# A change to a kernel

A Trainium2 kernel in raw Bass. Each change is traced through the code before it is run; then its result is given, and at the end why.

## The inputs

From the reference program:

~~~python
D_MODEL = 1024
BATCH = 1
SEQ = 256
DEPTH = 2
HEAD_DIM = 64
N_HEADS = 4
MIX_WIDTH = N_HEADS * HEAD_DIM
N_BRANCH = 4
NORM_EPS = 1e-6
MASK_VALUE = -1e30
SB_QBLOCK = 128
RWKV_DECAY_LORA = 64
RWKV_AAA_LORA = 64
RWKV_MV_LORA = 32
RWKV_GATE_LORA = 128
RWKV_GN_EPS = 64e-5
MOBA_BLOCK = 256
MOBA_TOPK = 3
MOBA_QCHUNK = 32
ROPE_THETA = 500000.0
ROPE_DIM = HEAD_DIM // 4
HGRN_CHUNK = 16
D_FF = -(-(8 * D_MODEL) // (3 * 256)) * 256
SB_COLS = 3 * MIX_WIDTH
RWKV_COLS = 3 * MIX_WIDTH + RWKV_DECAY_LORA + RWKV_AAA_LORA + RWKV_GATE_LORA
MOBA_COLS = 3 * MIX_WIDTH
HGRN_COLS = 4 * MIX_WIDTH
SB_OFF = 0
RWKV_OFF = SB_OFF + SB_COLS
MOBA_OFF = RWKV_OFF + RWKV_COLS
HGRN_OFF = MOBA_OFF + MOBA_COLS
GATE_OFF = HGRN_OFF + HGRN_COLS
IN_COLS = GATE_OFF + N_BRANCH * D_MODEL
DEPTH_2 = 1
GRID_W = 64
CTX_LEN = 256
MLA_HEADS = 8
QK_NOPE = 128
QK_ROPE = 64
V_DIM = 128
Q_LORA = 384
KV_LORA = 256
ROPE_BASE = 10000.0
ROPE_PAIRS = QK_ROPE // 4
Q_BLOCK = 128
ML_HEADS = 4
def setup_inputs(seed=0):
    out = dict(first_inputs(seed))
    for name, value in second_inputs(seed + 1).items():
        if name != "x":
            out[name + "_2"] = value
    return out
def setup_inputs(seed=0):
    import zlib
    import numpy as np
    out = dict(_drawn_inputs(seed))
    spreads = {}
    factors = {'rwkv_k_k': 5.491,
     'rwkv_gn_w': 5.96,
     'rwkv_gn_b': 6.034,
     'rwkv_v0': 5.82,
     'hgrn_gn_g': 6.109,
     'final_g': 2.674,
     'ctx_2': 3.308,
     'b_mod_2': 3.99,
     'norm1_2': 8.0,
     'q_norm_2': 8.0,
     'w_uq_2': 3.894,
     'kv_norm_2': 8.0,
     'conv_b_2': 8.0,
     'ml_norm_2': 8.0,
     'ml_skip_2': 8.0,
     'norm2_2': 8.0,
     'final_norm_2': 2.803}
    for name, (base, spread) in spreads.items():
        noise = np.random.default_rng([zlib.crc32(name.encode()), seed]).standard_normal(out[name].shape)
        drawn = base * np.exp(spread * noise) if base else spread * noise
        out[name] = jnp.asarray(drawn.astype(out[name].dtype))
    for name, factor in factors.items():
        out[name] = (out[name] * factor).astype(out[name].dtype)
    return out
~~~

## The kernel

This version passes the check below. Parts that the changes do not touch are left out, as marked.

~~~python
from contextlib import ExitStack
import numpy as np
import concourse.bass as bass
from concourse import mybir
ALU = mybir.AluOpType
ACT = mybir.ActivationFunctionType
F32 = mybir.dt.float32
I32 = mybir.dt.int32
U32 = mybir.dt.uint32
AX = mybir.AxisListType.X
L = 2
DFF = 2816
# ... lines 13 to 20 left out
NSLOT = 3
# ... lines 22 to 24 left out
def constants():
# ... lines 26 to 53 left out
    ch = np.arange(128) % 64
# ... lines 55 to 82 left out
    misc = np.zeros((128, 32), np.float32)
# ... lines 84 to 101 left out
        arrays.append(np.ascontiguousarray(np.concatenate([parts[k] for k in names], 1)))
# ... lines 103 to 121 left out
class Line:
# ... lines 123 to 129 left out
    def mark(self, *names):
        for name in names:
            assert not self.final or self.table[name] == (self.sem, self.n), name
            self.table[name] = (self.sem, self.n)
    def wait_ge(self, *names):
        for name in names:
            if name is None or (not self.final and name not in self.table):
                continue
            self.wait_at(*self.table[name])
# ... lines 139 to 145 left out
    def tt(self, out, x, y, op):
        self.own()
        return self.e.tensor_tensor(out, x, y, op)
    def ts(self, out, x, s1, op0, s2=None, op1=None):
        self.own()
        if s2 is None:
            return self.e.tensor_scalar(out, x, s1, None, op0)
        return self.e.tensor_scalar(out, x, s1, s2, op0, op1)
    def stt(self, out, x, s, y, op0, op1):
        self.own()
        return self.e.scalar_tensor_tensor(out=out, in0=x, scalar=s, in1=y, op0=op0, op1=op1)
# ... lines 157 to 159 left out
    def recip(self, out, x):
        self.own()
        return self.e.reciprocal(out, x)
# ... lines 163 to 168 left out
    def act(self, out, x, f, scale=1.0, bias=None, accum=None):
        self.own()
        kw = {}
        if bias is not None:
            kw["bias"] = bias
        if accum is not None:
            kw["accum_out"] = accum
        return self.e.activation(out, x, f, scale=scale, **kw)
# ... lines 177 to 185 left out
    def then_inc(self, sem, n):
        return self
class Counter:
    def wait_ge(self, sem, value):
        return Counted()
    def matmul(self, *a, **k):
        return Counted()
# ... lines 193 to 213 left out
        for _ in range(n):
# ... lines 215 to 218 left out
def build(nc, a, outs, coff, ooff, ocols):
    with ExitStack() as ctx:
# ... lines 221 to 224 left out
        s_slot = [sem(f"s_slot{i}_landed") for i in range(NSLOT + MORE + LOWER)]
# ... lines 226 to 235 left out
        banks = [ctx.enter_context(nc.psum_tensor(f"ps{i}", [128, 512], F32)) for i in range(8)]
# ... lines 237 to 278 left out
        misc = lambda i: c("misc")[:, i:i + 1]
        flat = lambda z: z.rearrange("p a b -> p (a b)")
# ... lines 281 to 324 left out
        mark = place["top"]
# ... lines 326 to 356 left out
        R.S = alloc(2, 2, 64)
# ... lines 358 to 455 left out
        E = Space()
        E.h2 = alloc(8, 256)
        E.h2t = halves(flat(E.h2))
        E.xs = alloc(8, 128)
        E.sq = flat(E.xs).rearrange("p (a n) -> p a n", a=4)
        E.lg = alloc(2, 16)
        E.rsc = alloc(2)
        E.aff = alloc(2, 16)
        E.rs = alloc(2, 3)
        E.sr = alloc(2, 4)
        E.gg = alloc(8)
        assert place["top"] <= LOW - LOWER * SLOT
        place["top"] = LOW
        E.bi = alloc(2, 512)
        E.Sm = alloc(2, 512)
        E.hid = alloc(2, 512)
        assert place["top"] <= ARENA - MORE * SLOT
        crow = flat(cc)
        top16 = flat(E.hid)
        E.at = halves(top16[:, 0:512])
        E.mx, E.ixu, E.ixf = (top16[:, 512 + 32 * i:544 + 32 * i] for i in range(3))
        E.SG = halves(low[:, top_2 - 256:top_2 + 768])
# ... lines 478 to 484 stand in the diff
        ps = lambda name: banks[bank_of.get(name, 0)][:, :]
        wslot = lambda name: slots[slot_of.get(name, 0)]
        IN1 = [("hq", 2560, 512, "cccc"), ("hg", 3072, 512, "01cc"), ("sq", 0, 512, "cccc"), ("sv", 512, 256, "01"),
               ("mq", 1792, 512, "cccc"), ("mv", 2304, 256, "01")]
        gate_col = lambda n, ch: 3584 + 1024 * n + 512 * ch
        at_ = lambda hd, t: 4 * (hd % 2) + 2 * (hd // 2) + t
# ... lines 491 to 502 left out
        FJOBS += [("d", (half, kc), k0) for half in range(2) for kc in range(3) for k0 in range(0, 8 if kc < 2 else 6, 4)]
# ... lines 504 to 509 left out
        TJOBS = []
        for nm, c0, w, N in IN2:
# ... lines 512 to 520 left out
        V_ORDER = [1, 0, 3, 2]
# ... lines 522 to 530 left out
        def sync_program(S):
            turn = {"n": 0}
            held, landed = {}, {}
            def load(name, *pieces, at=None):
# ... lines 535 to 538 left out
                S.wait_ge(held.get(i))
                for view, src in pieces:
                    S.e.dma_start(view(slots[i]), src).then_inc(s_slot[i], 16)
# ... lines 542 to 545 left out
            def columns(name, view, k, c0, w):
                load(name, (lambda t: t[:, 0:k * w], view[:, k * c0:k * (c0 + w)]))
# ... lines 548 to 568 left out
            S.e.dma_start(col[:, :], a["cols"]).then_inc(s_first, 16)
            S.e.dma_start(flat(x), a["x"]).then_inc(s_first, 16)
            for l in range(L):
                for c0, w in RP_LOADS:
                    columns(f"{l}w{c0}", a["w_in"][l], 8, c0, w)
                    if l == 0 and c0 == RP_LOADS[0][0]:
                        S.e.dma_start(cst0[:, :], a["cst0"]).then_inc(s_cst0, 16)
                if l == 0:
                    S.e.dma_start(early, a["early"]).then_inc(s_par, 16)
                    S.e.dma_start(late, a["late"]).then_inc(s_par, 16)
# ... lines 579 to 585 left out
                for _ in mods:
# ... lines 587 to 589 left out
                for half in range(2):
                    columns(f"{l}o{half}", a["w_out"][l], 8, 512 * half, 512)
                for j in FJOBS:
                    if j[0] == "f" and j[2] == 0:
                        load(fname(l, j), (lambda t: t, a["w_ffn_up"][l, j[1]]))
                    if j[0] == "d" and j[2] == 0:
                        half, kc = j[1]
                        nk = 8 if kc < 2 else 6
                        load(fname(l, j), (lambda t: t[:, 0:nk * 512],
                                           a["w_ffn_down"][l, half, :, 4096 * kc:4096 * kc + 512 * nk]))
            for nm, c0, w, N in IN2:
                for s0 in range(0, w, 512):
                    columns(f"t{nm}{s0}", a["w_in_2"], 8, c0 + s0, min(512, w - s0))
            for ch in range(2):
                columns(f"uq{ch}", a["w_uq_2"], 3, 768 * ch, 768)
            load("qkblk", (lambda t: t[:, 0:2048], a["qk_blocks"]))
            for ch in range(2):
# ... lines 607 to 628 stand in the diff
            turn = {"m": 0, "p": 0, "f": 0, "w": 0}
            pool = {"m": [0, 1, 2, 3, 4], "p": [5, 6, 7], "f": list(range(8)), "w": list(range(8))}
            freed = {}
            ident, ones = c("ident"), c("ones")
            def take_bank(i, made, release):
                PE.wait_ge(freed.get(i))
                bank_of[made] = i
                freed[i] = release
                return banks[i]
            def take(kind, made, release):
                which = pool[kind]
                turn[kind] += 1
                return take_bank(which[(turn[kind] - 1) % len(which)], made, release)
# ... lines 642 to 652 left out
            def units(l, nm, c0, w, parts):
                wt = halves(wslot(f"{l}w{c0}")[:, 0:8 * w], 8)
# ... lines 655 to 677 left out
            def modulation(l):
                PE.wait_ge("cc")
                for g3 in MOD_PARTS[l]:
                    b = take_bank(5, f"mod{g3}.ps", f"mod{g3}.row")
                    for kq in range(4):
# ... lines 683 to 688 left out
                        ins.then_inc(*PE(f"mod{g3}{kq}.used"))
# ... lines 690 to 697 left out
            def rwkv(l):
# ... lines 699 to 728 left out
                one(b[:, :], c("blk"), flat(R.t1)).then_inc(*PE(f"{l}kn.ps"))
# ... lines 730 to 732 left out
                one(b[:, :], c("blk"), flat(R.t1)).then_inc(*PE(f"{l}bo.ps"))
# ... lines 734 to 791 left out
                for t in range(2):
                    if t:
                        PE.wait_ge(f"{l}S")
# ... lines 795 to 821 left out
                    if t == 0:
# ... lines 823 to 828 left out
                        ins.then_inc(*PE(f"{l}S.ps"))
# ... lines 830 to 837 left out
            def stick(l):
# ... lines 839 to 841 left out
                for pr in range(2):
                    hds = (2 * pr, 2 * pr + 1)
                    bs = {hd: take("m", f"{l}sz{hd}.ps", f"{l}lk{hd}") for hd in hds}
                    for hd in hds:
                        one(bs[hd][:, 0:256], kh(hd)[:, 0:128], qh(hd))
                    for hd in hds:
                        one(bs[hd][:, 256:384], kh(hd)[:, 128:256], qh(hd)[:, 128:256]).then_inc(*PE(f"{l}sz{hd}.ps"))
# ... lines 849 to 852 left out
                for pr in range(2):
                    hds = (2 * pr, 2 * pr + 1)
                    bs = {hd: take("m", f"{l}sa{hd}.ps", f"{l}sa{hd}") for hd in hds}
# ... lines 856 to 878 left out
            def moba(l):
# ... lines 880 to 887 left out
                for pr in range(2):
                    hds = (2 * pr, 2 * pr + 1)
                    PE.wait_ge(f"{l}mqk")
                    bs = {hd: take("m", f"{l}ms{hd}.ps", f"{l}mp{hd}") for hd in hds}
# ... lines 892 to 895 left out
                    for hd in hds:
                        PE.e.matmul(bs[hd][:, 0:128], ident, ng, start=False, stop=False)
                        PE.e.matmul(bs[hd][:, 256:384], ident, ng, start=False, stop=True).then_inc(*PE(f"{l}ms{hd}.ps"))
# ... lines 899 to 915 left out
            def hgrn(l):
                bs = [take("m", f"{l}hs{n}.ps", f"{l}hs{n}") for n in range(2)]
# ... lines 918 to 925 left out
                for lev in range(8):
                    bs = [take("m", f"{l}hl{lev}{n}.ps", f"{l}hl{lev}{n}") for n in range(2)]
# ... lines 928 to 974 left out
            def ffn(l):
                turn["f"], turn["m"] = 0, 4
                for m, j in enumerate(FJOBS):
# ... lines 978 to 997 left out
                    else:
                        half, kc = j[1]
                        k0 = 8 * kc + j[2]
                        if k0 == 0:
                            bs = [take_bank(4 * half + i, f"{l}dn{half}{i}.ps", f"{l}x{4 * half + i}") for i in range(4)]
                        for i in range(4):
# ... lines 1004 to 1009 left out
                            if k0 + kn == 22:
                                ins.then_inc(*PE(f"{l}dn{half}{i}.ps"))
# ... lines 1012 to 1014 left out
            for l in range(L):
                pool["m"], pool["p"] = [0, 1, 2, 3, 4], [5, 6, 7]
                rw = rwkv(l)
                for n, i in enumerate(RP):
                    c0, w = next(z for z in RP_LOADS if z[0] <= 768 + 128 * i)
                    ld = f"{l}w{c0}"
# ... lines 1021 to 1025 left out
                    PE.wait_ge(ld)
# ... lines 1027 to 1053 left out
                for half in range(2):
                    w = halves(wslot(f"{l}o{half}")[:, 0:4096], 8)
                    for m in range(4):
                        i = 4 * half + m
                        PE.wait_ge(f"{l}o{half}")
# ... lines 1059 to 1066 left out
            def columns_of(m, part):
                nm, ld, z, o, n, N, end = TJOBS[m]
# ... lines 1069 to 1118 left out
            for j in range(2):
                PE.wait_ge(f"qp{2 * j + 1}0")
                b = take("m", f"qr{j}.ps", f"qr{j}")
                one(b[:, :], c("arot"), flat(T.qpe[:, 2 * j:2 * j + 2, :])).then_inc(*PE(f"qr{j}.ps"))
# ... lines 1123 to 1173 left out
            def stats():
# ... lines 1175 to 1202 left out
                for y, nm, read in ((1, "bf", "lg"), (0, "bi", "gr")):
                    b = take_bank(7, f"{nm}.ps", read)
                    for d in range(2):
                        order = [0, 1, 2, 3] if d == 0 else V_ORDER
# ... lines 1207 to 1225 left out
                one(b[:, 0:32], c("flip"), flat(T.XT[:, 1, :, :])).then_inc(*PE("gn.ps"))
# ... lines 1227 to 1286 left out
            PE.wait_ge("to0")
            bs = [take_bank(i, f"tx{i}.ps", f"x2{i}") for i in range(4)]
# ... lines 1289 to 1297 left out
            PE.wait_ge("to1")
# ... lines 1299 to 1323 left out
            for hh in range(2):
                for t in range(2):
                    b = take_bank(2 * t + hh, f"h2{t}{hh}.ps", f"h2{t}{hh}")
                    transposes([(b[:, 128 * i:128 * i + 128], E.h2[:, 4 * hh + i, 128 * t:128 * t + 128])
                                for i in range(4)]).then_inc(*PE(f"h2{t}{hh}.ps"))
# ... lines 1329 to 1356 left out
            def residual(t, hh):
                for i in range(4):
                    PE.e.matmul(banks[4 + 2 * t + hh][:, 128 * i:128 * i + 128], x[:, 4 * hh + i, 128 * t:128 * t + 128],
# ... lines 1360 to 1365 left out
            between = {(0, "gate", i): (lambda i=i: first_tokens(i + 2)) for i in range(6)}
            between[0, "gate", 6] = slots_of_tokens
            for z in range(2):
                between[0, "up", 4 + z] = lambda z=z: turned_weights(z)
                between[0, "up", 6 + z] = lambda z=z: row("g2b", 6 + z, z, lambda i: mod[:, 40 + i, 0:1])
                for g_ in range(3):
                    between[g_, "down", z] = lambda g_=g_, z=z: tokens_of(g_ + 1, z)
                between[3, "down", z] = lambda z=z: row("fb", z, z, lambda i: pc("final_norm_2", i))
                for t in range(2):
                    between[1, "gate", 1 + 2 * t + z] = lambda t=t, z=z: residual(t, z)
            def stream(g_, nm, lhs, bs):
                for k in range(8):
                    w = wslot(f"e{g_}{nm}{k}").rearrange("p (e n) -> p e n", e=4)
                    PE.wait_ge(f"e{g_}{nm}{k}", f"xs0{k}" if (g_, nm) == (0, "gate") else None)
                    for ch in range(2):
                        for e_ in range(4):
                            ins = PE.e.matmul(bs[ch][32 * e_:32 * e_ + 32, :], lhs(k, e_),
                                              w[:, e_, 512 * ch:512 * ch + 512], start=k == 0, stop=k == 7)
                    ins.then_inc(*PE(f"e{g_}{nm}{k}.used"))
                    if (g_, nm, k) in between:
# ... lines 1386 to 1399 stand in the diff
                mine = lambda k, e_: E.xs[:, k, 32 * e_:32 * e_ + 32]
                if g_:
                    PE.wait_ge(f"xg{g_}1")
                bs = [take_bank(ch, f"eg{g_}{ch}.ps", f"eg{g_}{ch}") for ch in range(2)]
                stream(g_, "gate", mine, bs)
                bs = [take_bank(2 + ch, f"eu{g_}{ch}.ps", f"eu{g_}{ch}") for ch in range(2)]
                stream(g_, "up", mine, bs)
                PE.wait_ge(f"eu{g_}1")
                for ch in range(2):
                    b = take_bank(ch, f"et{g_}{ch}.ps", f"et{g_}{ch}")
                    transposes([(b[:, 128 * i:128 * i + 128], E.hid[:, ch, 128 * i:128 * i + 128])
# ... lines 1411 to 1418 stand in the diff
                return A.act(out, z, Copy)
            def squares(name, sq, src, D):
                A.act(sq, src, ACT.Square, scale=float(D) ** -0.5).then_inc(*A(f"{name}.sq"))
            def inverse_root(name, rs, eps=misc(1)):
                A.wait_ge(f"{name}.ss")
                A.act(rs, ps(f"{name}.ss")[:, 0:rs.shape[1]], Ln, bias=eps).then_inc(*A(f"{name}.ln"))
                A.act(rs, rs, Exp, scale=-0.5).then_inc(*A(f"{name}.rs"))
            def evict(l, nm, i, out, f=Copy, scale=1.0, bias=None, name=None):
                A.wait_ge(f"{l}{nm}{i}.ps")
                A.act(out, ps(f"{l}{nm}{i}.ps")[:, 0:256], f, scale=scale, bias=bias).then_inc(
# ... lines 1429 to 1473 left out
            def rwkv(l):
# ... lines 1475 to 1479 left out
                for i in range(2):
                    A.act(R.av[:, i, :], ps(f"{l}av.ps")[:, 256 * i:256 * i + 256], Tanh, scale=0.5,
                          bias=ha0[:, l, i:i + 1]).then_inc(*A())
# ... lines 1483 to 1489 left out
                if l:
                    yield
                    A.wait_ge(f"{l}vg.ps")
                    for i in range(2):
                        A.act(R.vg[:, i, :], ps(f"{l}vg.ps")[:, 256 * i:256 * i + 256], Tanh, scale=0.5,
                              bias=hv0[:, i:i + 1]).then_inc(*A())
# ... lines 1496 to 1520 left out
                A.act(R.st[:, 1, :], R.st[:, 1, :], Ln, scale=1.0 / 64, bias=misc(2)).then_inc(*A())
# ... lines 1522 to 1524 left out
            def stick(l):
# ... lines 1526 to 1531 left out
                A.act(K.az, K.az, Ln, bias=misc(0)).then_inc(*A(f"{l}az"))
# ... lines 1533 to 1555 left out
            def hgrn(l):
                yield from none(9)
                A.wait_ge(f"{l}hvar")
                A.act(H.st[:, 1, :], H.st[:, 1, :], Ln, scale=1.0 / 64, bias=misc(1)).then_inc(*A())
# ... lines 1560 to 1562 left out
            def split(l, m):
                j = FJOBS[m]
                A.wait_ge(fname(l, j), f"{l}s{m - 3}.used" if m > 2 else None)
                high_part(f"{l}sh{m}", F.buf[m % 3][:, 0, 0:fwidth(j)],
                          wslot(fname(l, j))[:, foff(j):foff(j) + fwidth(j)])
            def split2(m):
                nm, ld, z, o, n, N, end = TJOBS[m]
                A.wait_ge(ld, tused(m - 3))
                high_part(f"tsh{m}", tbuf(m)[:, 0, 0:8 * n], wslot(ld)[:, 2048 * z:2048 * z + 8 * n])
            def context(m):
# ... lines 1573 to 1577 left out
                if 26 <= m < 30:
                    for i in (2 * m - 52, 2 * m - 51):
                        A.wait_ge(f"cn.t{i}")
                        A.act(fr(T.hc[:, 0, 0, i, :]), T.ymla[:, i, :], ACT.Identity, bias=mod[:, i, 1:2]).then_inc(
# ... lines 1582 to 1604 left out
            def begin(l, i, name):
                A.wait_ge(name)
                A.act(B.xg[:, i, :], x[:, i, :], Copy, scale=pc(("norm1_g", l), i)).then_inc(*A(f"{l}xg{i}"))
                A.act(B.gates[:, i, :], x[:, i, :], ACT.Square, scale=1.0 / 32).then_inc(*A())
            A.wait_at(s_first, 32)
            for l in range(L):
                if l == 0:
                    for i in range(4, 8):
                        A.act(B.xg[:, i, :], x[:, i, :], Copy, scale=pc(("norm1_g", 0), i)).then_inc(*A(f"0xg{i}"))
# ... lines 1614 to 1630 left out
                if l == 1:
                    A.e.dma_start(flat(T.ctxT), a["ctx"]).then_inc(s_ctx, 16)
# ... lines 1633 to 1636 left out
                for i in range(8):
                    A.wait_ge(f"{l}xo{i}")
                    A.act(fr(F.hh[:, i, :]), x[:, i, :], Copy, scale=pc(("norm2_g", l), i)).then_inc(*A(f"{l}n2.hi{i}"))
# ... lines 1640 to 1652 left out
            for i in range(8):
                A.wait_ge(f"ln.t{i}")
                A.act(fr(T.hc[:, 1, 0, i, :]), T.ymla[:, i, :], ACT.Identity, bias=mod[:, i, 0:1]).then_inc(*A())
                A.act(T.hx[:, i, :], T.ymla[:, i, :], ACT.Identity, bias=mod[:, i, 0:1]).then_inc(*A(f"hx{i}"))
            inverse_root("fin", T.rs1)
            def xm_out(lo):
                for i in (lo, lo + 1):
                    A.wait_ge(f"xm{i}.ps", "gate_rows.used")
# ... lines 1661 to 1685 left out
            for h in range(2):
                A.wait_ge(f"qk{h}.ps")
                A.act(T.qk[:, 4 * h:4 * h + 4, :], v4(ps(f"qk{h}.ps")), Copy, scale=1.0 / 16).then_inc(*A(f"qk{h}"))
# ... lines 1689 to 1732 left out
            def stats():
# ... lines 1734 to 1738 left out
                A.act(s0, s0, Ln, bias=misc(0)[0:64]).then_inc(*A("lsig"))
# ... lines 1740 to 1754 left out
            for i in range(8):
                A.act(T.xs[:, i, :], T.xc[:, i, 256:512], Copy, scale=pc("ml_skip_2", i)).then_inc(*A(f"xs_{i}"))
# ... lines 1757 to 1761 left out
            def cell(d, q):
                for hd in (q, q + 2):
# ... lines 1764 to 1768 left out
                    for s4 in range(4):
                        A.act(T.AE[d, q][:, s4, :], ps(f"mb{d}{hd}.ps")[:, 0:256], ACT.Relu,
                              bias=stat(d, "g", s4)[:, hd:hd + 1]).then_inc(*A())
# ... lines 1772 to 1783 left out
            A.act(T.ss, T.ss, Ln, scale=1.0 / 256, bias=misc(1)).then_inc(*A())
# ... lines 1785 to 1792 left out
            for i in range(8):
                A.wait_ge(f"x2{i}", "gg")
                A.act(E.h2[:, i, :], x[:, i, :], Copy, scale=E.gg[:, i:i + 1]).then_inc(*A(f"z{i}.x"))
            A.wait_ge("tok.ss")
            A.act(E.rsc, ps("tok.ss")[:, 0:2], ACT.Sqrt, scale=1.0 / 1024, bias=misc(1)).then_inc(*A("tok.sqrt"))
# ... lines 1798 to 1800 left out
            for t in range(2):
                for hh in range(2):
                    A.wait_ge("h210.ps" if (t, hh) == (0, 0) else "h201.ps" if t == 0 else "h211.ps")
                    A.act(E.h2t[:, t, 512 * hh:512 * hh + 512], ps(f"h2{t}{hh}.ps"), Copy,
                          scale=E.rsc[:, t:t + 1]).then_inc(*A(f"h2{t}{hh}"))
            def slots_out(i, z):
                return A.act(E.xs[:, i, :], z, ACT.Identity, bias=mod[:, 24 + i, 0:1])
# ... lines 1808 to 1810 left out
            for g_ in range(4):
                A.wait_ge(f"e{g_}gate7.used", "bi2")
                for ch in range(2):
                    A.act(E.hid[:, ch, :], ps(f"eg{g_}{ch}.ps"), ACT.Silu).then_inc(*A(f"eg{g_}{ch}"))
# ... lines 1815 to 1821 left out
                for h in range(2):
                    if g_ < 3:
                        A.wait_ge(f"xg{g_ + 1}{h}.ps")
                        for i in range(4):
                            ins = slots_out(4 * h + i, ps(f"xg{g_ + 1}{h}.ps")[:, 128 * i:128 * i + 128])
                            ins.then_inc(*(A(f"xg{g_ + 1}{h}") if i == 3 else A()))
                    else:
# ... lines 1829 to 1841 stand in the diff
                V.wait_ge(f"{name}.rs")
                for i in range(n):
                    V.stt(dst[:, i, :], src[:, i, :], gcol[:, i:i + 1], rs, mul, mul).then_inc(*V())
                    if shift is not None:
                        V.ts(dst[:, i, :], dst[:, i, :], g2[:, i:i + 1], mul, shift[:, i:i + 1], add).then_inc(*V())
                    V.mark(f"{name}.h{i}")
                V.mark(f"{name}.out")
            def one_plus_inverse(z, name=None):
                V.ts(z, z, 1.0, add).then_inc(*V())
                V.recip(z, z).then_inc(*V(name) if name else V())
# ... lines 1852 to 1858 left out
            def none(n):
                for _ in range(n):
                    yield
            def input_unit(l, nm, i):
                if nm == "hg" and i > 1:
                    hg = B.hg[:, i - 2, :]
                    V.wait_ge(f"{l}hg{i}.th")
                    V.stt(hg, hg, 1.0, ps(f"{l}hg{i}.ps")[:, 0:256], add, mul).then_inc(*V(f"{l}hg{i}.out"))
# ... lines 1867 to 1894 left out
            def rwkv(l):
# ... lines 1896 to 1904 left out
                else:
# ... lines 1906 to 1911 left out
                    V.stt(R.dv, R.vg, 1.0, R.dv, add, mul).then_inc(*V())
                    V.stt(R.v, R.dv, 0.5, R.v, mul, add).then_inc(*V(f"{l}v"))
# ... lines 1914 to 1924 left out
                for i in range(2):
                    V.stt(R.t1[:, i, :], R.r[:, i, :], pc(("rwkv_r_k", l), i), R.k[:, i, :], mul, mul).then_inc(*V())
# ... lines 1927 to 1933 left out
                V.recip(R.em, chk(R.ee)[:, :, :, 0]).then_inc(*V())
                for i in range(2):
                    V.stt(R.AR[:, i, :, 0, :], chk(R.kk)[:, i], -1.0, chk(R.ee)[:, i], mul, mul).then_inc(*V())
# ... lines 1937 to 1970 left out
                for t in range(2):
# ... lines 1972 to 1982 left out
                    if t == 0:
                        V.wait_ge(f"{l}S.ps")
                        for i in range(2):
                            V.ts(R.S[:, 0, i, :], ps(f"{l}S.ps")[:, 64 * i:64 * i + 64], R.ec[:, i, 127:128],
                                 mul).then_inc(*V())
                            V.ts(R.S[:, 1, i, :], R.S[:, 0, i, :], R.em[:, i, 1:2], mul).then_inc(*V())
# ... lines 1989 to 2019 left out
            def moba(l):
# ... lines 2021 to 2027 left out
                for pr in range(2):
# ... lines 2029 to 2035 left out
                    for hd in hds:
                        V.wait_ge(f"{l}mp{hd}")
                        V.recip(M.st[:, hd, :, 0:1], M.st[:, hd, :, 2:3]).then_inc(*V())
# ... lines 2039 to 2087 left out
            def branch(l, n, buf, between=None):
                for mm in range(4):
# ... lines 2090 to 2093 left out
                    if n == 1:
                        V.stt(B.mg[:, two, :], B.mg[:, two, :], 1.0, b, add, mul).then_inc(*V(f"{l}b{n}{mm}"))
                    else:
                        V.stt(B.tm, buf[:, two, :], 1.0, b, add, mul).then_inc(*V(f"{l}b{n}{mm}"))
# ... lines 2098 to 2102 left out
            def split(l, m):
                j = FJOBS[m]
                w_ = fwidth(j)
                V.wait_ge(f"{l}sh{m}", f"{l}s{m - 3}.used" if m > 2 else None)
# ... lines 2107 to 2110 left out
            def split2(m):
                nm, ld, z, o, n, N, end = TJOBS[m]
# ... lines 2113 to 2116 left out
            def context(m):
# ... lines 2118 to 2140 left out
                if 26 <= m < 30:
                    V.wait_ge("cn.rs")
                    for i in (2 * m - 52, 2 * m - 51):
                        V.stt(T.ymla[:, i, :], T.ctxT[:, i, :], gain_c[:, i:i + 1], T.crs, mul, mul).then_inc(
# ... lines 2145 to 2154 left out
            def ffn(l):
# ... lines 2156 to 2174 left out
                for m, j in enumerate(FJOBS):
# ... lines 2176 to 2185 left out
                    if j[0] == "d" and j[1][1] == 2 and j[2] == 4:
                        half = j[1][0]
                        for i in range(4):
                            V.wait_ge(f"{l}dn{half}{i}.ps")
                            xi = x[:, 4 * half + i, :]
                            V.tt(xi, xi, ps(f"{l}dn{half}{i}.ps")[:, 0:256], add).then_inc(*V(f"{l}x{4 * half + i}"))
                            if l == 1:
                                V.stt(fin_sq[:, 4 * half + i, :], xi, z_col[:, 4 * half + i:4 * half + i + 1], xi, mul,
                                      mul).then_inc(*V("z1.sq") if half and i == 3 else V())
# ... lines 2195 to 2210 left out
            for l in range(L):
# ... lines 2212 to 2218 left out
                for n, i in enumerate(RP):
                    V.stt(B.h[:, n, :], x[:, n, :], pc(("norm1_g", l), n), B.rs, mul, mul).then_inc(*V(f"{l}h{n}"))
# ... lines 2221 to 2223 left out
                    V.stt(R.p[:, i, :], R.p[:, i, :], pc(("rwkv_mu", l), i), R.rp[:, i, 1:257], mul, add).then_inc(
# ... lines 2225 to 2262 left out
                for i in range(8):
                    V.wait_ge(f"{l}xo{i}.ps")
                    V.stt(x[:, i, :], ps(f"{l}xo{i}.ps")[:, 0:256], 0.5, x[:, i, :], mul, add).then_inc(*V(f"{l}xo{i}"))
                    V.wait_ge(f"{l}n2.hi{i}")
                    V.stt(fr(F.hl[:, i, :]), x[:, i, :], pc(("norm2_g", l), i), F.hh[:, i, :], mul, sub).then_inc(
# ... lines 2268 to 2276 left out
            for i in range(8):
                V.stt(T.ymla[:, i, :], x[:, i, :], gain_x[:, i:i + 1], T.R, mul, mul).then_inc(*V(f"ln.t{i}"))
# ... lines 2279 to 2283 left out
            def conv(lo, hi_):
                for i in range(lo, hi_):
# ... lines 2286 to 2289 left out
                    for o in range(1, 5):
                        V.stt(d, src(o), pc("conv_w_2", 8 * o + i), d, mul, add).then_inc(*V())
# ... lines 2292 to 2316 left out
            V.wait_ge("ukv1.used")
            V.memset(T.gtp, 0.0).then_inc(*V())
            V.memset(T.onr, 1.0).then_inc(*V("qn.read"))
            def gates2():
                def out(nm, i):
                    if nm == "gm":
# ... lines 2323 to 2325 left out
                        V.stt(T.sgz[:, i, :], T.sgz[:, i, :], 1.0, g, add, mul).then_inc(*V(f"gz{i}"))
                    if nm == "ga":
                        V.wait_ge(f"ga{i}", f"ao{i}")
                        V.stt(T.ymla[:, i, :], T.gtm[:, i % 2, :], 1.0, T.ymla[:, i, :], add, mul).then_inc(*V(f"gy{i}"))
                for nm, c0, o in GATES2:
                    yield from late(4, lambda i, nm=nm, o=o: out(nm, o // 128 + i))
            def heads_of(q):
                st, P = T.ast[q], T.P[q]
                for hd in range(q, 8, 3):
# ... lines 2335 to 2340 left out
                    for t in range(2):
                        V.wait_ge(f"aP{hd}{t}")
                        V.recip(st[:, t, 0:1], st[:, t, 2:3]).then_inc(*V())
# ... lines 2344 to 2347 left out
            def stats():
# ... lines 2349 to 2363 left out
                V.stt(s0, ps("bf.ps")[0:64, :], 0.0, s0, ALU.min, sub).then_inc(*V("lg"))
# ... lines 2365 to 2407 left out
            def cell(d, q):
                AE, dn = T.AE[d, q], T.dn[d, q]
                for hd in (q, q + 2):
# ... lines 2411 to 2419 left out
                    for t in range(2):
# ... lines 2421 to 2424 left out
                        V.stt(dn[:, 0:1], dn[:, 2:3], T.em[:, d, t, hd:hd + 1], b[:, 256:257], big, big).then_inc(*V())
                        V.recip(dn[:, 1:2], dn[:, 0:1]).then_inc(*V())
# ... lines 2427 to 2429 left out
                        else:
                            V.stt(hv, b[:, 0:256], dn[:, 1:2], hv, mul, add).then_inc(*V(f"ch{d}{hd}{t}"))
# ... lines 2432 to 2441 left out
            for i in range(8):
                y = T.yT[:, i, :]
                V.wait_ge(f"xs_{i}")
                V.stt(y, y, pc("ml_norm_2", i), T.xs[:, i, :], mul, add).then_inc(*V())
                V.tt(y, y, T.sgz[:, i, :], mul).then_inc(*V())
                V.stt(y, y, 0.5, T.ymla[:, i, :], mul, add).then_inc(*V(f"yT{i}"))
            V.tt(E.gg, sc2, pc("norm2_2", 0, 8), mul).then_inc(*V("gg"))
            for lo, hi_ in ((0, 4), (4, 5), (5, 6), (6, 7), (7, 8)):
                for i in range(lo, hi_):
                    V.wait_ge(f"tx{i}.ps")
                    V.stt(x[:, i, :], ps(f"tx{i}.ps")[:, 0:256], mod_half[:, i:i + 1], x[:, i, :], mul, add).then_inc(
# ... lines 2453 to 2459 left out
            V.recip(E.rsc, E.rsc).then_inc(*V())
            V.wait_ge("crow")
            for t in range(2):
                V.wait_ge(f"lgt{t}.ps")
                V.stt(E.lg[:, t, :], ps(f"lgt{t}.ps")[:, 0:16], E.rsc[:, t:t + 1], crow, mul, add).then_inc(
# ... lines 2465 to 2470 left out
            V.recip(E.rs[:, :, 0], E.rs[:, :, 2]).then_inc(*V())
# ... lines 2472 to 2495 left out
            V.tt(E.Sm[:, :, 0:128], ps("bx.ps")[:, 0:128].unsqueeze(1).to_broadcast([128, 2, 128]),
                 c("misc")[:, 4:6].unsqueeze(2).to_broadcast([128, 2, 128]), ALU.is_equal).then_inc(*V())
# ... lines 2498 to 2501 left out
            for t in range(2):
                V.ts(E.Sm[:, t, 128:512], ps("bx.ps")[:, 128:512], misc(4 + t), ALU.is_equal).then_inc(*V())
# ... lines 2504 to 2506 left out
                V.tt(E.SG[:, t, :], E.Sm[:, t, :], ps("by.ps"), mul).then_inc(*V())
            V.mark("SG")
            for g_ in range(4):
                V.wait_ge(f"e{g_}up7.used", f"eg{g_}1")
                for ch in range(2):
                    V.tt(E.hid[:, ch, :], E.hid[:, ch, :], ps(f"eu{g_}{ch}.ps"), mul).then_inc(*V(f"eu{g_}{ch}"))
# ... lines 2513 to 2532 stand in the diff
                                         ("v", s_v, vector_program), ("sp", s_out, sync_program)):
                    q = Line(Counter(), s, table, False)
                    q.name = name
                    program(q)
                for name, s, program in (("pe", s_pe, tensor_program), ("sp", s_out, sync_program)):
                    q = Line(Counter(), s, table, False)
# ... lines 2539 to 2546 left out
        def _(e):
            start("sp", e, s_out, sync_program)
        @block.scalar
        def _(e):
            start("a", e, s_a, scalar_program)
        @block.vector
        def _(e):
            start("v", e, s_v, vector_program)
        @block.tensor
        def _(e):
# ... lines 2557 to 2569 left out
def rows_on_partitions(v, k):
    v = np.asarray(v)
    return v.reshape(k, 128, v.shape[-1]).transpose(1, 0, 2).reshape(128, -1)
def column_blocks(v, widths):
    v = np.asarray(v)
    ends = np.cumsum(widths)
    return np.concatenate([rows_on_partitions(v[:, e - w:e], v.shape[0] // 128) for e, w in zip(ends, widths)], 1)
def pack_weights(inputs):
# ... lines 2578 to 2582 left out
    out["w_ffn_up"] = [[np.concatenate([rows_on_partitions(w[nm][l][:, 256 * ch:256 * ch + 256], 8)
                                        for nm in ("w_ffn_gate", "w_ffn_up")], 1) for ch in range(11)] for l in range(L)]
    out["w_ffn_down"] = [[np.concatenate([rows_on_partitions(w["w_ffn_down"][l][1024 * kc:1024 * kc + 1024,
                                                                                512 * half:512 * half + 512],
                                                             8 if kc < 2 else 6) for kc in range(3)], 1)
                          for half in range(2)] for l in range(L)]
# ... lines 2589 to 2591 left out
    w2 = np.concatenate([w2[:, 0:704], w2[:, 640:704], w2[:, 704:]], 1)
    out["w_in_2"] = column_blocks(w2, [256, 128, 256, 128] + 4 * [256] + 6 * [512])
    uq = np.asarray(inputs["w_uq_2"][0]).reshape(384, 2, 4, 192)
    uq = np.concatenate([uq[..., 0:128].reshape(384, 2, 512), uq[..., 128:192].reshape(384, 2, 256)], 2)
    out["w_uq_2"] = column_blocks(uq.reshape(384, 1536), [768, 768])
    out["w_ukv_2"] = column_blocks(inputs["w_ukv_2"][0], [1024, 1024])
    out["w_out_2"] = column_blocks(inputs["w_out_2"][0], [512, 512])
# ... lines 2599 to 2604 stand in the diff
    for l in range(L):
        out[0:64, 256 * l:256 * l + 256] = inputs["rwkv_w2"][l]
        out[64, 256 * l:256 * l + 256] = inputs["rwkv_w0"][l]
        out[64:128, 512 + 256 * l:768 + 256 * l] = inputs["rwkv_a2"][l]
        out[:, 1024 + 256 * l:1280 + 256 * l] = inputs["rwkv_g2"][l]
    out[:, 1536:1600] = rows_on_partitions(inputs["rwkv_v1"][0], 2)
    out[0:32, 1600:1856] = inputs["rwkv_v2"][0]
    return np.ascontiguousarray(np.concatenate([first, out], 1))
def pack_late(inputs):
    out = np.zeros((128, LATE), np.float32)
    out[:, 0:128] = rows_on_partitions(inputs["w_router_2"][0], 8)
    out[0, 128:144] = np.asarray(inputs["b_gate_2"]).reshape(16)
    return out
def pack_gate_rows(v):
    v = np.asarray(v).reshape(24, 32, 1, 4, 16) * np.ones((1, 1, 4, 1, 1), np.float32)
    return np.ascontiguousarray(v.reshape(24, 128, 64).transpose(1, 0, 2).reshape(128, 1536))
def turned_blocks(inputs):
    out = np.zeros((128, 2, 8, 32, 4), np.float32)
    for z, nm in enumerate(("w_qblk_2", "w_kblk_2")):
        v = np.asarray(inputs[nm]).reshape(8, 32, 4, 4)
        for b in range(32):
            out[4 * b:4 * b + 4, z, :, b, :] = v[:, b].transpose(2, 0, 1)
    return np.ascontiguousarray(out.reshape(128, 2048))
def pack_columns(inputs):
    out = []
    def put(v, n):
        out.append(np.asarray(v).reshape(n, 128).T)
# ... lines 2632 to 2665 left out
~~~

## The check

Each version is built for the chip and then run in the instruction-level simulator with its race detector on. The run must end, and the outputs must be finite and agree with the reference within bounds. A version can fail by a data race, a semaphore race, a deadlock, NaN or inf, wrong values, a read of memory that it has not written, or a refusal by the build. The simulator fills memory that was never written with NaN and refuses most reads of bytes that still belong to an earlier tile.

## Change 1, to the kernel above

~~~diff
--- before.py
+++ after.py
@@ -478,7 +478,7 @@
         assert coff["e16"][1] >= 768
         E.SGT = flat(E.bi).rearrange("p (a n) -> p a n", a=4)
         E.hT = flat(E.hid).rearrange("p (a n) -> p a n", a=8)
-        E.y = flat(E.hid)
+        E.y = [flat(E.hid) for _ in range(3)] + [flat(E.h2)[:, 0:1024]]
         E.g2b, E.fb = flat(E.SG), flat(E.Sm)
         E.ot = halves(flat(x))
         table, slot_of, bank_of = {}, {}, {}
@@ -607,22 +607,23 @@
                 columns(f"ukv{ch}", a["w_ukv_2"], 2, 1024 * ch, 1024)
             for nm, c0, o in GATES2:
                 columns(f"t{nm}{o}", a["w_in_2"], 8, c0 + o, 512)
-            for half in range(2):
-                columns(f"to{half}", a["w_out_2"], 8, 512 * half, 512)
-            ring_ = [(turn["n"] + i) % NSLOT for i in range(NSLOT)]
-            order = ring_[:1] + [5, 6, 7, 8] + [3, 4] + [9, 10] + ring_[1:]
+            columns("to0", a["w_out_2"], 8, 0, 512)
+            ring_ = [(turn["n"] + 1 + i) % NSLOT for i in range(NSLOT)]
+            order = [5, 6, 7, 8] + ring_[:1] + [3, 4] + [9, 10] + ring_[1:]
             n = 0
             for g_ in range(4):
                 for nm in ("gate", "up", "down"):
                     for k in range(8):
-                        if n == 1:
+                        if n == 0:
                             S.wait_ge("cells.pe", "cells.v", "cells.a")
+                        if n == 2:
+                            columns("to1", a["w_out_2"], 8, 512, 512)
                         if n == 5:
                             S.wait_ge("yT7", "gates2.pe")
                         load(f"e{g_}{nm}{k}", (lambda t: t, a[f"w_e_{nm}_2"][g_, k]), at=order[n % len(order)])
                         n += 1
             for t in range(2):
-                S.wait_ge(f"out{t}")
+                S.wait_ge(f"out{t}.v", f"out{t}.a")
                 S.e.dma_start(outs[0, 128 * t:128 * t + 128, :], E.ot[:, t, :]).then_inc(s_out, 16)
             S.e.wait_ge(s_out, 32)
         def tensor_program(PE):
@@ -1386,14 +1387,31 @@
                         between[g_, nm, k]()
                     if g_ and nm == "gate" and k == 0:
                         combine(g_ - 1)
-            def combine(g_):
-                for t in range(2):
-                    for ch in range(2):
+            def last_down(bs):
+                for ch in range(2):
+                    for n in range(4):
+                        ld = f"e3down{4 * ch + n}"
+                        w = wslot(ld).rearrange("p (k e n) -> p k e n", k=2, e=4)
+                        PE.wait_ge(ld)
+                        for z in range(2):
+                            k = 2 * n + z
+                            for e_ in range(4):
+                                ins = PE.e.matmul(bs[ch][32 * e_:32 * e_ + 32, :], E.hT[:, k, 32 * e_:32 * e_ + 32],
+                                                  w[:, z, e_, :], start=k == 0, stop=k == 7)
+                        ins.then_inc(*PE(f"{ld}.used"))
+                        if (3, "down", 4 * ch + n) in between:
+                            between[3, "down", 4 * ch + n]()
+                        if ch and n == 1:
+                            combine(3, (0,))
+                combine(3, (1,))
+            def combine(g_, halves_=(0, 1)):
+                for ch in halves_:
+                    for t in range(2):
                         PE.wait_ge(f"y{g_}{ch}", "sgt0", "sgt1")
                         if g_ == 0:
                             take_bank(4 + 2 * t + ch, f"acc{t}{ch}.ps", f"os{t}{ch}")
                         ins = PE.e.matmul(banks[4 + 2 * t + ch][:, :], E.SGT[:, g_, 128 * t:128 * t + 128],
-                                          E.y[:, 512 * ch:512 * ch + 512], start=g_ == 0, stop=g_ == 3)
+                                          E.y[g_][:, 512 * ch:512 * ch + 512], start=g_ == 0, stop=g_ == 3)
                         if g_ == 3:
                             ins.then_inc(*PE(f"acc{t}{ch}"))
             for g_ in range(4):
@@ -1411,8 +1429,10 @@
                                 for i in range(4)]).then_inc(*PE(f"et{g_}{ch}.ps"))
                 PE.wait_ge(f"et{g_}1")
                 bs = [take_bank(2 + ch, f"ed{g_}{ch}.ps", f"y{g_}{ch}") for ch in range(2)]
-                stream(g_, "down", lambda k, e_: E.hT[:, k, 32 * e_:32 * e_ + 32], bs)
-            combine(3)
+                if g_ < 3:
+                    stream(g_, "down", lambda k, e_: E.hT[:, k, 32 * e_:32 * e_ + 32], bs)
+                else:
+                    last_down(bs)
         def scalar_program(A):
             Exp, Ln, Copy, Tanh = ACT.Exp, ACT.Ln, ACT.Copy, ACT.Tanh
             def take_copy(out, z):
@@ -1829,13 +1849,16 @@
                         A.wait_ge(f"fb{h}.ps")
                         take_copy(E.fb[:, 512 * h:512 * h + 512], ps(f"fb{h}.ps")).then_inc(*A(f"fb{h}"))
             A.e.preload_act_table(ACT.Sqrt)
-            for t in range(2):
-                for ch in range(2):
+            for ch in range(2):
+                for t in range(2):
                     A.wait_ge(f"acc{t}{ch}")
                     A.act(flat(E.xs)[:, 512 * ch:512 * ch + 512], banks[4 + 2 * t + ch][:, :], ACT.Square,
                           accum=E.sr[:, t, ch:ch + 1]).then_inc(*A(f"osq{t}{ch}"))
-                A.wait_ge(f"oss{t}")
-                A.act(E.sr[:, t, 3:4], E.sr[:, t, 2:3], ACT.Sqrt, scale=1.0 / 1024, bias=misc(1)).then_inc(*A(f"ort{t}"))
+            A.wait_ge("oss")
+            A.act(E.sr[:, :, 3:4], E.sr[:, :, 2:3], ACT.Sqrt, scale=1.0 / 1024, bias=misc(1)).then_inc(*A("ort"))
+            A.wait_ge("orr")
+            for t in range(2):
+                A.act(E.ot[:, t, 0:512], E.ot[:, t, 0:512], Copy, scale=E.sr[:, t, 0:1]).then_inc(*A(f"out{t}.a"))
         def vector_program(V):
             mul, add, sub, big = ALU.mult, ALU.add, ALU.subtract, ALU.max
             def scaled(name, dst, src, n, gcol, rs, g2=None, shift=None):
@@ -2513,20 +2536,24 @@
                 for ch in range(2):
                     V.wait_ge(f"et{g_}{ch}.ps")
                     V.cp(E.hT[:, 4 * ch:4 * ch + 4, :], v4(ps(f"et{g_}{ch}.ps"))).then_inc(*V(f"et{g_}{ch}"))
-                V.wait_ge(f"e{g_}down7.used", "g2b1")
                 for ch in range(2):
-                    V.tt(E.y[:, 512 * ch:512 * ch + 512], ps(f"ed{g_}{ch}.ps"),
+                    V.wait_ge(f"e{g_}down{7 if g_ < 3 else 4 * ch + 3}.used", "g2b1")
+                    V.tt(E.y[g_][:, 512 * ch:512 * ch + 512], ps(f"ed{g_}{ch}.ps"),
                          E.g2b[:, 512 * ch:512 * ch + 512], mul).then_inc(*V(f"y{g_}{ch}"))
-            V.wait_ge("fb1")
-            for t in range(2):
-                V.wait_ge(f"osq{t}1")
-                V.tt(E.sr[:, t, 2:3], E.sr[:, t, 0:1], E.sr[:, t, 1:2], add).then_inc(*V(f"oss{t}"))
-                V.wait_ge(f"ort{t}")
-                V.recip(E.sr[:, t, 0:1], E.sr[:, t, 3:4]).then_inc(*V())
-                for ch in range(2):
-                    o = slice(512 * ch, 512 * ch + 512)
-                    V.stt(E.ot[:, t, o], banks[4 + 2 * t + ch][:, :], E.sr[:, t, 0:1], E.fb[:, o], mul, mul).then_inc(*V())
-                V.mark(f"out{t}")
+                    if g_ == 3:
+                        V.wait_ge("fb1")
+                        o = slice(512 * ch, 512 * ch + 512)
+                        for t in range(2):
+                            if (t, ch) == (1, 1):
+                                break
+                            V.wait_ge(f"osq{t}{ch}")
+                            V.tt(E.ot[:, t, o], banks[4 + 2 * t + ch][:, :], E.fb[:, o], mul).then_inc(*V())
+            V.wait_ge("osq11")
+            V.tt(E.sr[:, :, 2:3], E.sr[:, :, 0:1], E.sr[:, :, 1:2], add).then_inc(*V("oss"))
+            V.wait_ge("ort")
+            V.recip(E.sr[:, :, 0:1], E.sr[:, :, 3:4]).then_inc(*V("orr"))
+            V.ts(E.ot[:, 0, 512:1024], E.ot[:, 0, 512:1024], E.sr[:, 0, 0:1], mul).then_inc(*V("out0.v"))
+            V.stt(E.ot[:, 1, 512:1024], banks[7][:, :], E.sr[:, 1, 0:1], E.fb[:, 512:1024], mul, mul).then_inc(*V("out1.v"))
         for final in (False, True):
             if not final:
                 for name, s, program in (("pe", s_pe, tensor_program), ("a", s_a, scalar_program),
@@ -2599,6 +2626,9 @@
     for nm in ("gate", "up", "down"):
         v = np.asarray(inputs[f"w_e_{nm}_2"][0]).reshape(4, 4, 8, 128, 1024)
         out[f"w_e_{nm}_2"] = v.transpose(0, 2, 3, 1, 4).reshape(4, 8, 128, 4096)
+        if nm == "down":
+            last = v[3].reshape(4, 4, 2, 128, 2, 512).transpose(4, 1, 3, 2, 0, 5).reshape(8, 128, 4096)
+            out["w_e_down_2"] = np.concatenate([out["w_e_down_2"][:3], last[None]], 0)
     return {n: np.ascontiguousarray(np.asarray(v)) for n, v in out.items()}
 def pack_early(inputs, first):
     out = np.zeros((128, EARLY), np.float32)
~~~

### Trace

1. Hunks in order.
   - (a) `E.y` becomes a list. Groups 0-2 use `flat(E.hid)`; group 3 uses `flat(E.h2)[:, 0:1024]`.
   - (b) Sync program: `to1` is issued before expert load n=2, the slot order is rotated, the cells wait moves to n=0, and the output waits use two names per t.
   - (c) PE: new `last_down`, and `combine` becomes ch-major with a selectable half.
   - (d) The group loop calls `last_down` for g=3.
   - (e) ScalarE tail: ch-major squares, one joint Sqrt, and Copy scaling of the left output halves.
   - (f) VectorE tail: y is waited for per half, with early products by `E.fb`, a joint add and reciprocal, and final scaling.
   - (g) Packing: the group 3 down weights are rearranged.

2. Slots. Let n0 be the turn at `to0`, which takes slot n0%3.
   - `ring_` is now (n0+2, n0, n0+1)%3. The old code computed it at turn n0+2, giving the same triple.
   - The order is 5,6,7,8,ring0,3,4,9,10,ring1,ring2: 11 distinct slots, as before.
   - Does any slot lose its guard? Slot 5 is now n=0, and `if n == 0: S.wait_ge("cells.pe", "cells.v", "cells.a")` precedes it. Slot 3 is still n=5, behind `yT7` and `gates2.pe`. Slots 9 and 10 are n=7 and n=8, later still. Only ring0 moved, to n=4, and it needs just its `held` wait.

3. `to1` at n=2 goes through `load` with no `at`. Whether `load` advances the turn when `at` is given is in left-out lines.
   - If it does not, `to1` gets (n0+1)%3, as before.
   - If it does, two expert loads make it (n0+3)%3, the slot of `to0`. `S.wait_ge(held.get(i))` then orders it behind the use of `to0`.
   - Could this deadlock? The loads ahead of it wait for the cells, and PE asks for `to0` and `to1` only after them. No cell needs `to1`, so there is no cycle in the printed lines.

4. Expert slot reuse. `e3down7` is n=95 and replaces n=84, which is `e3up4`. PE marks that used before any group 3 down work. `last_down` waits for all eight names and marks `.used` for each.

5. Packing against indices.
   - `v[3]` is (e, k, p, col). The reshape gives (e, n, z, p, ch, 512), with k=2n+z.
   - Transpose (4,1,3,2,0,5) gives (ch, n, p, z, e, 512), so the row is 4ch+n and the columns are 2·4·512=4096.
   - The kernel reads `wslot(ld).rearrange("p (k e n) -> p k e n", k=2, e=4)` and `w[:, z, e_, :]`. First trip: row 0, k=0. Middle: ch=1, n=1, row 5, k=2,3. Last: row 7, k=6,7. All match `E.hT[:, k, ...]`.
   - Groups 0-2 keep the old layout through `[:3]`.

6. Accumulation in `last_down`. Bank 2 is complete over k=0..7 before bank 3 starts. Each expert writes one 32-partition quadrant, with `start=k == 0`. The Trainium skill's PSUM page says that a first matmul clears bits per bank and quadrant, so four starts on different quadrants do not clear one another. The interleaved `combine(3, (0,))` writes banks 4 and 6 and leaves bank 3's open group alone.

7. `between[3,"down",0]` and `[..,1]` fire at indices 0 and 1, both with ch=0. They appear to take banks 0 and 1, whose last release names are `et30` and `et31`; VectorE marks both before the down phase. The body of `row` is left out.

8. Does y for group 3 overwrite live data?
   - y30 is written while PE still reads `E.hT`, which aliases `E.hid`. The new target is `E.h2`, so those reads survive.
   - `E.h2` is 8·256=2048 columns and `E.h2t` shares it. The registered token transfers end with `between[2, "down", z]`, which fills group 3.
   - VectorE waits for `e3down3.used`, a later PE increment than any of those. This is closed by `V.wait_ge(f"e{g_}down{7 if g_ < 3 else 4 * ch + 3}.used", "g2b1")`.
   - For g<3 the wait is still index 7 before `E.hid` is overwritten.

9. Combines 0-2. The order is now banks 4, 6, 5, 7. For g=0 each is taken before its start matmul, and `residual` first runs at gate k=1, after `combine(0)` at k=0. ScalarE rewrites `E.hid` only after `e{g_}gate7.used`, which follows `combine(g_-1)`. The group 0 start flag reaches each bank once.

10. Possible cycle at the tail.
    - VectorE writes y30, then waits for `fb1`, `osq00` and `osq10` before y31.
    - PE's `combine(3, (0,))` needs only y30, because `halves_` is (0,), and it marks acc00 and acc10. ScalarE's ch-major loop meets those first.
    - `fb1` comes from the PE row at index 1, before that combine, and from ScalarE before its squares. ScalarE's left-out lines in the group loop are unchanged.
    - VectorE then reaches `e3down7.used`, which PE passes without y31, and writes y31. PE marks acc01 and acc11, and ScalarE marks osq01 and osq11.
    - A t-major order on ScalarE would have locked here; `for ch in range(2):` outermost closes it.

11. Bank conflicts. VectorE reads bank 4 after osq00 while ScalarE may read bank 6. It reads 6 after osq10 while PE may write bank 3, 5 or 7. It reads 5 after osq01 while ScalarE reads 7, and reads 7 after osq11. y30 reads bank 2 while PE writes 3 and 4-bank work waits on y30. No bank is shared at one time.

12. Output buffer. `E.ot` is x. The last readers of x are the `residual` matmuls in group 1, ahead of acc00, and VectorE's first write follows osq00. Are t=0 and t=1 in x disjoint? Yes: columns 0:1024 and 1024:2048. ScalarE scales `E.ot[:, t, 0:512]` after `orr`, a VectorE count later than both left products. VectorE's concurrent right-half work touches 512:1024 only.

13. Statistics. `osq11` is ScalarE's fourth square, so all of `sr[:, :, 0:2]` is present. Then come `oss`, Sqrt into column 3, `ort`, the reciprocal into column 0, and `orr`. Column 0 is overwritten only after VectorE's own add, which `own()` orders. Operands [128,2,1] match on both sides. The scales `E.sr[:, t, 0:1]` are [128,1], and a Copy with a pointer scale is already used for `E.h2t`.

14. Arithmetic. Left halves and (0,1): acc·fb, then times the root inverse. (1,1): acc·inverse·fb. Each block gets each factor once. The break at (1,1) is matched by the final `stt` on `banks[7]`.

15. Stores. `S.wait_ge(f"out{t}.v", f"out{t}.a")` covers both writers. The marks exist for t=0 and 1, and the old names `oss{t}`, `ort{t}` and `out{t}` are gone from every printed waiter.

16. Weighing. No fault is found. The riskiest new access is VectorE's early write of y30 into `E.h2` while PE is mid-way through the down product; the `e3down3.used` wait closes it. The new tail interleaving is closed by ch-major order on both PE and ScalarE. What remains is the unseen `load` body and any unseen use of `E.y` or `E.h2`. The forecast is that the check passes.

Verdict before the run: it passes the check (chance of passing: 87 in 100).

### Result

The version passed the check. It also gave the right result on a Trainium2 chip.

## Why change 1 passed

A near version failed with a data race:

~~~text
PsumBankConflict: PSUM bank conflict (core 0): DVE READ(ps4) and the earlier Activation READ(ps4) both use PSUM bank 4, partitions 0-31, and nothing orders them: the earlier instruction is Activation instruction #681 and engine DVE is only synchronized with Activation instructions through #680.
Prior Instruction I-2370 : ACT Activation wait:S[s_a_results]>=677 out=[dt.float32@low_set+6072:[[15456, 128], [1, 512]], dt.float32@low_set+7168:[[15456, 128], [1, 1]]] in=[dt.float32@ps4_set:[[512, 128], [1, 512]], 0, 1, 0] func=ActivationFunctionType.Square  update:S[s_a_results]++1
[cut]
~~~

From that version to this one:

~~~diff
--- before.py
+++ after.py
@@ -1859,5 +1859,5 @@
             A.wait_ge("orr")
             for t in range(2):
-                A.act(E.ot[:, t, 512:1024], E.ot[:, t, 512:1024], Copy, scale=E.sr[:, t, 0:1]).then_inc(*A(f"out{t}.a"))
+                A.act(E.ot[:, t, 0:512], E.ot[:, t, 0:512], Copy, scale=E.sr[:, t, 0:1]).then_inc(*A(f"out{t}.a"))
         def vector_program(V):
             mul, add, sub, big = ALU.mult, ALU.add, ALU.subtract, ALU.max
@@ -2545,5 +2545,7 @@
                         o = slice(512 * ch, 512 * ch + 512)
                         for t in range(2):
-                            V.wait_ge(f"acc{t}{ch}")
+                            if (t, ch) == (1, 1):
+                                break
+                            V.wait_ge(f"osq{t}{ch}")
                             V.tt(E.ot[:, t, o], banks[4 + 2 * t + ch][:, :], E.fb[:, o], mul).then_inc(*V())
             V.wait_ge("osq11")
@@ -2551,6 +2553,6 @@
             V.wait_ge("ort")
             V.recip(E.sr[:, :, 0:1], E.sr[:, :, 3:4]).then_inc(*V("orr"))
-            for t in range(2):
-                V.ts(E.ot[:, t, 0:512], E.ot[:, t, 0:512], E.sr[:, t, 0:1], mul).then_inc(*V(f"out{t}.v"))
+            V.ts(E.ot[:, 0, 512:1024], E.ot[:, 0, 512:1024], E.sr[:, 0, 0:1], mul).then_inc(*V("out0.v"))
+            V.stt(E.ot[:, 1, 512:1024], banks[7][:, :], E.sr[:, 1, 0:1], E.fb[:, 512:1024], mul, mul).then_inc(*V("out1.v"))
         for final in (False, True):
             if not final:
~~~

The easiest place to break was the VectorE product of an accumulator with `E.fb`, moved into the group 3 loop beside the ScalarE squares of the same banks. PE's `acc{t}{ch}` only says that the sum is complete. Both ScalarE (`ACT.Square` on `banks[4 + 2 * t + ch]`) and VectorE read it next.

The near version waited with `V.wait_ge(f"acc{t}{ch}")`. Its message names that pair: Activation instruction #681, a Square reading `ps4` (I-2370), against a DVE read of `ps4`, with DVE synchronized only through #680.

This version waits with `V.wait_ge(f"osq{t}{ch}")`, so each square has finished before VectorE reads banks 4, 6 and 5. Bank 7 is skipped by the `break` at (1, 1). Its final `stt` reads `banks[7]` only after `V.wait_ge("osq11")` and `ort`.

The rule comes from the PSUM skill page: two different engines on one bank and 32-partition quadrant must be ordered, even read against read. The message applies the same rule.

The new wait closes no cycle. `combine(3, (0,))` needs only the first y half, and ScalarE squares ch-major, so `osq00` and `osq10` arrive before VectorE writes the second half. The version passed in the simulator and gave the right result on the chip.

The trace in hindsight. The forecast was right. Step 11 decided it, with step 10 showing that the `osq` waits close no cycle.

Step 2, "Only ring0 moved", is false: slots 5, 6, 7 and 8 also moved, from n=1..4 to n=0..3, which is why the cells wait moved to n=0.

Step 11, "while PE may write bank 3, 5 or 7", is false: during the bank 6 product y31 is not yet written, and `combine(3, (1,))` waits for it, so only bank 3 can be written.

Step 3 rested on the left-out body of `load`, step 7 on that of `row`, and step 13 on `own()`. The pass settles step 16's doubts for this version: nothing in `load`, or in unseen uses of `E.y` or `E.h2`, broke it.

To carry over. When a VectorE read of a PSUM accumulator is moved beside a ScalarE read of the same bank, check that one of the two waits for the other reader's completion, not only the matmul's, and that this wait closes no cycle through the next accumulation.
